# A change to a kernel

A Trainium2 kernel in raw Bass. Each change is traced through the code before it is run; then its result is given, and at the end why.

## The inputs

From the reference program:

~~~python
D_MODEL = 1024
BATCH = 1
SEQ = 512
DEPTH = 2
GRID_W = 64
CTX_LEN = 256
EPS = 1e-6
N_Q_HEADS = 8
N_KV_HEADS = 2
HEAD_DIM = 64
ATTN_WIDTH = N_Q_HEADS * HEAD_DIM
KV_WIDTH = N_KV_HEADS * HEAD_DIM
QKV_WIDTH = ATTN_WIDTH + 2 * KV_WIDTH
Q_BLOCK = 128
ROPE_THETA = 10000.0
CHUNK = 128
GMLP_GROUPS = 4
GMLP_WIDTH = D_MODEL // 4
CONV_WIDTH = D_MODEL // 4
CONV_K = 31
MIX_WIDTH = ATTN_WIDTH + GMLP_WIDTH + CONV_WIDTH
IN_WIDTH = QKV_WIDTH + 2 * GMLP_WIDTH + 2 * CONV_WIDTH
PEER_HEADS = 8
N_KEYS = 128
N_EXPERTS = N_KEYS * N_KEYS
PEER_TOPK = 16
PEER_QDIM = 256
PEER_TOKEN_BLOCK = 128
ALPHA = (2 * DEPTH) ** 0.25
BETA = (8 * DEPTH) ** -0.25
kernel_name = "hybrid_parallel_heads_peer_dit_block"
~~~

The reference program's inputs, by name, type and shape:

~~~text
x: float32 [1, 512, 1024]
c: float32 [1, 1024]
ctx: float32 [1, 256, 1024]
c_ctx: float32 [1024]
w_mod: float32 [2, 1024, 6144]
b_mod: float32 [2, 6144]
w_in: float32 [2, 1024, 1792]
q_norm_g: float32 [2, 64]
k_norm_g: float32 [2, 64]
gmlp_ln_g: float32 [2, 256]
gmlp_ln_b: float32 [2, 256]
gmlp_w_s: float32 [2, 4, 128, 128]
gmlp_b_s: float32 [2, 4, 128]
conv_w_dw: float32 [2, 31, 256]
conv_b_dw: float32 [2, 256]
conv_ln_g: float32 [2, 256]
conv_ln_b: float32 [2, 256]
conv_w_pw: float32 [2, 256, 256]
conv_b_pw: float32 [2, 256]
w_out: float32 [2, 1024, 1024]
ln1_g: float32 [2, 1024]
ln1_b: float32 [2, 1024]
ln2_g: float32 [2, 1024]
ln2_b: float32 [2, 1024]
peer_w_q: float32 [2, 1024, 2048]
peer_sub_keys: float32 [2, 8, 2, 128, 128]
peer_u: float32 [2, 16384, 1024]
peer_v: float32 [2, 16384, 1024]
~~~

## The kernel

This version passes the check below. Parts that the changes do not touch are left out, as marked.

~~~python
from contextlib import ExitStack
import concourse.bass as bass
from concourse import mybir
ALU = mybir.AluOpType
ACT = mybir.ActivationFunctionType
AX_X = mybir.AxisListType.X
F32 = mybir.dt.float32
U32 = mybir.dt.uint32
P = 128
D = 1024
KD = D // P
DEPTH = 2
LAT, CTXL = 512, 256
NLAT, NCTX = LAT // P, CTXL // P
NB = NLAT + NCTX
TOK = LAT + CTXL
EPS = 1e-6
HD = 64
# ... lines 19 to 26 left out
TAPS = 31
PAD = TAPS // 2
PH = 8
NK = 128
TOPK = 16
NEXP = NK * NK
SLOTS = PH * TOPK
# ... lines 34 to 36 left out
BW = 256
OUTC = D // BW
QC = 2 * PH * P // BW
MODS = 6
MG = 4
UR, VR = 6, 8
# ... lines 43 to 50 left out
BLOCKS = [NB, NLAT]
# ... lines 52 to 74 left out
def block_at(layer, place):
    return (place + NLAT) % NB if BLOCKS[layer] == NB else place
# ... lines 77 to 89 left out
class Stage:
    def __init__(self, kind, layer, members, pace, front, base):
        self.kind, self.layer, self.members, self.pace, self.front, self.base = kind, layer, members, pace, front, base
# ... lines 93 to 101 left out
        if kind in "IR":
# ... lines 103 to 109 left out
            g |= {"i_mm": m * n, "i_ev": m * n, "i_qr": q, "i_qn": q, "i_tu": len(self.items), "i_ta": len(self.act_items)}
            if self.full:
                g |= {k: n for k in ("i_vs", "i_vr", "i_vn", "i_yg", "i_gl")}
        if kind == "T":
            g = {"t_end": 1}
            self.slots = 16 if n == NLAT else 12
        if kind == "C":
            g = {k: n for k in ("c_ct", "c_cy", "c_st", "c_rt", "c_cn", "c_si", "c_tr", "c_se")} | {"c_pw": 2, "c_pe": 2}
        if kind == "K":
            g = {"sk_ld": 16, "sk_tr": 4, "sk_ev": 4}
        if kind == "D":
            g = {k: NQ * n for k in ("at_s", "at_max", "at_exp", "at_rcp", "at_nrm", "at_t", "at_tev", "at_pv", "at_oev")}
        if kind == "F":
# ... lines 123 to 129 stand in the diff
    def chunks(self):
        if self.kind == "M":
            return self.c1 - self.c0
        if self.kind in "IR":
            return len(self.kinds)
        return {"F": OUTC, "G": QC}.get(self.kind, 0)
    def plan(self):
        n = self.n
        at = {k: c * n for c, k in enumerate(self.kinds)}
# ... lines 139 to 152 left out
def program():
    base, every, chunks = {}, [], 0
    def one(spec, front):
# ... lines 156 to 159 left out
        for name, count in s.gives.items():
            base[name] = base.get(name, 0) + count
        every.append(s)
        return s
    def part(specs, front):
        return [tuple(one(x, front) for x in spec) if isinstance(spec[0], tuple) else one(spec, front) for spec in specs]
    front, beside = [], []
    for layer in range(DEPTH):
        front.append(part(FRONT[layer], True))
        beside.append(part(BESIDE[layer], False))
    return every, front, beside, base
# ... lines 171 to 177 stand in the diff
        self.earlier = [{n: sum(totals(k)[n] for k in range(layer)) for n in totals(0)} for layer in range(DEPTH)]
    def __getitem__(self, name):
        return self.sems[name]
    def at(self, layer, name, count):
        return self.sems[name], self.earlier[layer][name] + count
    def of(self, stage, name, count):
        return self.sems[name], stage.base.get(name, 0) + count
def build(nc, a, rope_cos, rope_sin, out, debug=None):
    with ExitStack() as ctx:
        def sb(name, shape, dt=F32):
            return ctx.enter_context(nc.sbuf_tensor(name, shape, dt))
        def sem(name):
            return ctx.enter_context(nc.semaphore(name))
        every, front, beside, _ = program()
# ... lines 192 to 203 left out
        ident = sb("ident", [P, P])
# ... lines 205 to 224 left out
        cin = sb("cin", [P, 2, LAT + 2 * PAD])
        QS_AT = 2 * KD * BW
        ROWS_AT = QS_AT + 2 * 3 * P
        LROWS_AT = ROWS_AT + 5 * D
        V_RING = LROWS_AT + 4 * D
        U_RING = V_RING + VR * D
        ARENA = U_RING + UR * D
        arena = sb("arena", [P, ARENA])
        PS = ctx.enter_context(nc.psum_tensor("PS", [P, 8, 512], F32))
        PSf = PS[:, :, :].rearrange("p b n -> p (b n)")
        modd = nc.dram_tensor("modd", (DEPTH, 2, 6 * D), F32).ap()
# ... lines 236 to 260 left out
        w2, qs, frows, lrows, vring, uring = carve(arena, 0, ARENA, [2, KD, BW], [2, 3 * P], [5, D], [4, D], [VR, D], [UR, D])
# ... lines 262 to 274 left out
        modst = hTl[:, :, :].rearrange("p k n -> p (k n)")[:, 0:MODS * BW].rearrange("p (g n) -> p g n", g=MODS)
        bias1, = carve(arena, ROWS_AT, LROWS_AT, [MODS, BW])
        def streams(q):
            return slice(WIN * q, WIN * q + 2)
# ... lines 279 to 297 left out
        def frow(s, i):
            if s.context or s.front:
                return lrows[:, i, :] if i < 4 else (row4 if s.context else row4_1)
            return frows[:, i, :]
# ... lines 302 to 333 left out
        S = Signals({n: sem(n) for n in names})
# ... lines 335 to 339 left out
        for s in every:
            for c in range(s.chunks()):
# ... lines 342 to 349 left out
                loads = 16
                if s.kind in "IR" and s.kinds[c][0] == "q":
                    loads = 64
                value = uses.get((kind, slot), 0) + loads
                uses[(kind, slot)] = value
                place_of[(s.chunk, c)] = (kind, nth, slot, value)
        def chunk_at(s, c):
            kind, _, slot, _ = place_of[(s.chunk, c)]
            return {"pre": wpre, "up": upre}[kind][slot] if kind != "w2" else w2[:, slot, :, :]
        def landed(kind, slot):
            return {"pre": s_wp, "up": s_up, "w2": s_w2}[kind][slot]
        def idle(s):
            for _ in range(s.members[0]):
# ... lines 363 to 368 stand in the diff
            return PS[:, 2:6, 0:KD], PS[:, 6, 0:GROUPS + 2 * (TAPS + 2)], PS[:, 7, :]
        def staged(parts, table, clock):
            for part in parts:
                group = [table[s.kind](s) for s in (part if isinstance(part, tuple) else (part,)) if s.kind != "W"]
                if not isinstance(part, tuple) and part.kind == "W":
                    while clock[0] < part.members[0]:
# ... lines 375 to 388 left out
        def earlier(eng, s, *names):
            for name in names:
                if s.base.get(name, 0):
                    eng.wait_ge(S[name], s.base[name])
        block = ctx.enter_context(nc.Block())
        @block.sync
        def _(sp):
# ... lines 396 to 404 left out
            def chunk(s, c):
# ... lines 406 to 408 left out
                if (kind, slot) in holder:
                    sp.wait_ge(*used(*holder[(kind, slot)]))
                holder[(kind, slot)] = (s, c)
                if s.kind == "M":
# ... lines 413 to 415 left out
                    sp.dma_start(flat_dst, w[:, 2 * part:2 * part + 2, :]).then_inc(ready, 16)
                    return
                if s.kind in "IR":
                    w = a["w_in"][s.layer]
                    k = s.kinds[c]
                    if k[0] == "q":
                        for j in range(2):
                            for g in range(NKV):
                                h = g * REP + 2 * int(k[1]) + j
                                part = slice((j * NKV + g) * HD, (j * NKV + g + 1) * HD)
                                sp.dma_start(dst[:, :, part], w[:, h * HD:(h + 1) * HD].rearrange("(k p) n -> p k n", p=P)).then_inc(ready, 16)
                        return
                    at = {"kv": AW, "u": QKV, "gv": QKV + GW, "a": QKV + 2 * GW, "g": QKV + 2 * GW + CW}[k]
                    sp.dma_start(dst, w[:, at:at + BW].rearrange("(k p) n -> p k n", p=P)).then_inc(ready, 16)
                    return
                src = (a["w_out"] if s.kind == "F" else a["peer_w_q"])[s.layer]
                sp.dma_start(dst, src[:, c * BW:(c + 1) * BW].rearrange("(k p) n -> p k n", p=P)).then_inc(ready, 16)
            def row(dst, src, done):
                sp.dma_start(dst, src.partition_broadcast(P)).then_inc(done, 16)
            def small_weights(s):
                l = s.layer
                ws, rows, bsr = raw0 if s.front else raw1
                for dst, src in ((rows[0:TAPS, :], a["conv_w_dw"][l]), (rows[TAPS:TAPS + 1, :], a["conv_b_dw"][l:l + 1, :]),
                                 (rows[TAPS + 1:TAPS + 2, :], a["conv_b_pw"][l:l + 1, :]), (bsr[0:GROUPS, :], a["gmlp_b_s"][l]),
                                 (ws, a["gmlp_w_s"][l].rearrange("g p q -> p g q")), (wpw, a["conv_w_pw"][l].rearrange("(k p) n -> p k n", p=P))):
                    sp.dma_start(dst, src).then_inc(S["lw_ld"], 16)
# ... lines 442 to 444 left out
            def bias_rows(s):
                if s.layer:
                    earlier(sp, s, "ph_h", "q_s")
                b = a["b_mod"][s.layer].rearrange("(g q n) -> q g n", g=MODS, q=4)
                for q in range(4):
                    sp.dma_start((bias1 if s.layer else bias0)[streams(q), :, :], b[q].partition_broadcast(2)).then_inc(S["b_ld"], 16)
            def store_mod(s):
                sp.wait_ge(*S.of(s, "m_ev", s.gives["m_ev"]))
                lo, hi = s.stored[0], s.stored[-1] + 1
                to = modd[s.layer].rearrange("s (g q n) -> q s g n", g=MODS, q=4)
                for q in range(4):
                    sp.dma_start(to[q][:, lo:hi, :], modst[streams(q), lo:hi, :]).then_inc(S["m_st"], 16)
                sp.wait_ge(*S.of(s, "m_st", s.gives["m_st"]))
            def mixer_rows(s):
# ... lines 459 to 464 stand in the diff
                    mod = {0: 2, 3: 4, 4: 3}.get(i)
                    src = a[("ln1_g", "ln1_b")[i - 1]][s.layer] if mod is None else modd[s.layer, stream, mod * D:(mod + 1) * D]
                    row(frow(s, i), src, S["f_rows"])
            def last_rows(layer):
                streams = 2 if BLOCKS[layer] == NB else 1
                for stream in range(streams):
                    row(lrows[:, stream, :], modd[layer, stream, 5 * D:6 * D], S["l_rows"])
                row(lrows[:, 2, :], a["ln2_g"][layer], S["l_rows"])
                row(lrows[:, 3, :], a["ln2_b"][layer], S["l_rows"])
            def sub_keys(s):
                sp.dma_start(sk, a["peer_sub_keys"][s.layer].rearrange("h s k d -> k (h s) d")).then_inc(S["sk_ld"], 16)
            def flat(parts):
                return [s for part in parts for s in (part if isinstance(part, tuple) else (part,))]
            k0, m0, l0, i0, d0, m1, t0, c0, m2, f0 = flat(front[0])
            g0 = beside[0][0]
            for c in range(WP):
                chunk(m0, c)
            bias_rows(m0)
# ... lines 483 to 486 left out
            chunk(i0, 0)
# ... lines 488 to 503 left out
            for layer in range(DEPTH):
                todo = (flat(front[layer]) if layer else []) + flat(beside[layer][0 if layer else 1:])
                if layer:
                    sp.wait_ge(*S.at(layer - 1, "g_idx", PH * BLOCKS[layer - 1]))
                    sub_keys([s for s in todo if s.kind == "K"][0])
                for s in todo:
                    if s.kind == "L":
                        earlier(sp, s, "ph_h", "i_he", "i_qn")
                        small_weights(s)
                    if s.kind == "M":
                        bias_rows(s)
                    if s.kind == "F" and s.front:
                        sp.wait_ge(*S.at(layer - 1, "g_ud", SLOTS * BLOCKS[layer - 1]))
                    for c in range(s.chunks()):
                        if s.kind == "F" and c == OUTC - 1 and s.front:
                            sp.wait_ge(*S.at(layer - 1, "g_vd", SLOTS * BLOCKS[layer - 1]))
                        if s.kind == "F" and c == 2 and not s.front:
# ... lines 521 to 529 stand in the diff
                    if s.kind == "M":
                        store_mod(s)
            for t in range(NLAT):
                sp.wait_ge(*S.at(DEPTH - 1, "ep", t + 1))
                sp.dma_start(out[0, t * P:(t + 1) * P, :], X[:, t, :]).then_inc(s_out, 16)
            sp.wait_ge(s_out, 16 * NLAT)
        @block.gpsimd
        def _(pool):
# ... lines 538 to 540 left out
            ch(pool.iota(ident[:, :], [[1, P]], base=0, channel_multiplier=-1, allow_small_or_imprecise_dtypes=True))
            pool.iota(iota16[:, :], [[1, TOPK]], base=0, channel_multiplier=0, allow_small_or_imprecise_dtypes=True).then_inc(s_const, 1)
            pool.tensor_scalar(ident[:, :], ident[:, :], 0.0, None, ALU.is_equal).then_inc(s_const, 1)
            pool.memset(spread[:, :], 0.0).then_inc(s_const, 1)
            pool.memset(cin[:, :, :], 0.0).then_inc(s_cin, 1)
            pool.wait_ge(s_wp[0], 16)
            pool.dma_start(X[:, NLAT:NB, :], a["ctx"][0].rearrange("(b p) d -> p b d", p=P)).then_inc(s_loadc, 16)
            pool.wait_ge(S["lw_ev"], 1)
            pool.dma_start(X[:, 0:NLAT, :], a["x"][0].rearrange("(b p) d -> p b d", p=P)).then_inc(s_load0, 16)
            pool.dma_start(cosT[:, :, :, :].rearrange("p b a f -> p b (a f)"), rope_cos.rearrange("(b p) f -> p b f", p=P)).then_inc(s_load0, 16)
            pool.dma_start(sinT[:, :, :, :].rearrange("p b a f -> p b (a f)"), rope_sin.rearrange("(b p) f -> p b f", p=P)).then_inc(s_load0, 16)
            for layer in range(DEPTH):
# ... lines 553 to 565 left out
                def v_rows(g):
                    pair, half = divmod(g, 2)
                    pool.wait_ge(*S.at(layer, "g_ti", pair + 1))
                    for k in range(TOPK):
                        n = g * TOPK + k
                        if n >= VR:
                            pool.wait_ge(*S.at(layer, "g_vd", n - VR + 1))
# ... lines 573 to 592 left out
        def _(act):
            own = Chain(act, c_act)
            def copy(dst, src):
                return act.activation(dst, src, ACT.Copy)
            def root_of(dst, src, done, scale=1.0):
                return act.activation(dst, src, ACT.Sqrt, bias=eps[:, 0:1], scale=scale).then_inc(S[done], 1)
# ... lines 599 to 602 left out
            copy(order4[:, :].rearrange("p (q i) -> p q i", q=4), ident[:, :].rearrange("p (i q) -> p q i", q=4)).then_inc(s_order, 1)
            act.wait_ge(s_cin, 1)
            def small(s):
# ... lines 606 to 609 left out
                copy(modc[:, :, :, :, :].rearrange("p q a k s -> p q (a k s)"), columns).then_inc(S["lw_ev"], 1)
# ... lines 611 to 613 left out
                copy(cols[:, :], taps_at).then_inc(S["lw_ev"], 1)
                act.wait_ge(*S.of(s, "lw_tr", 3))
                copy(wsT, spatial.rearrange("p (g n) -> p g n", g=GROUPS)).then_inc(S["lw_ev"], 1)
                yield
            def projected(s):
                n, ta = s.n, [0]
                earlier(act, s, "t_end", "c_pe", "ph_h", "at_pv", "q_s", "i_tu", "m_st")
                def piece(f):
                    k, j = s.kinds[f // n], f % n
                    t, bank, dst = s.members[j], PS[:, 2 + f % 4, 0:BW], pj(s, s.kinds[f // n], j)
                    act.wait_ge(*S.of(s, "i_mm", f + 1))
                    if f == 0 and s.fresh:
                        act.wait_ge(*S.of(s, "i_tr", n))
                    if k == "kv" or k[0] == "q":
# ... lines 628 to 636 left out
                        ins.then_inc(S["i_ev"], 1)
                        act.wait_ge(*S.of(s, "i_ev", f + 1))
                        root_of(sq[:, j, at:at + heads], sq[:, j, at:at + heads], "i_qr", 1.0 / HD)
                    else:
                        how = {"a": ACT.Copy, "g": ACT.Sigmoid}.get(k, ACT.Gelu_apprx_tanh)
                        act.activation(dst, bank, how).then_inc(S["i_ev"], 1)
                def turned(r):
                    _, _, k, j = s.items[r]
                    t, bank = s.members[j], PS[:, 6 + r % 2, :]
                    act.wait_ge(*S.of(s, "i_tu", r + 1))
# ... lines 647 to 654 left out
                    ins.then_inc(S["i_ta"], 1)
                gv0 = s.first.get("gv")
                for i in range(s.begin, s.slots):
# ... lines 658 to 667 left out
                    if 0 <= i - 2 < n:
                        j, stream = i - 2, int(s.members[i - 2] >= NLAT)
# ... lines 670 to 675 left out
                        ins.then_inc(S["i_he"], 1)
# ... lines 677 to 689 left out
            def convolved(s):
                n = s.n
                _, cy, sT = conv(s)
                for i in range(n + 4):
                    if i < n:
                        act.wait_ge(*S.of(s, "c_ct", i + 1))
                        copy(cy[:, i, :], PS[:, 2 + i % 2, 0:CW]).then_inc(S["c_cy"], 1)
# ... lines 697 to 702 left out
                    if 0 <= i - 3 < n:
                        j = i - 3
                        act.wait_ge(*S.of(s, "c_tr", j + 1))
                        copy(sT[:, :, j * P:(j + 1) * P], PS[:, 4 + j % 2, 0:CW].rearrange("p (k n) -> p k n", k=2)).then_inc(S["c_se"], 1)
                    if i == n + 3:
                        for mo in range(2):
                            at = GROUPS + mo * (TAPS + 2) + TAPS + 1
                            act.wait_ge(*S.of(s, "c_pw", mo + 1))
                            dst = hTl[:, 6 + mo, s.members[0] * P:(s.members[0] + n) * P] if s.members[0] < NLAT else hTc[:, 6 + mo, :]
                            act.activation(dst, PS[:, 6 + mo, 0:n * P], ACT.Identity, bias=cols[:, at:at + 1]).then_inc(S["c_pe"], 1)
                    yield
            def keyed(s):
                for _ in range(6 if s.layer == 0 else 0):
                    yield
                for j in range(4):
                    act.wait_ge(*S.of(s, "sk_tr", j + 1))
                    copy(skT[:, 4 * j:4 * j + 4, :], PS[:, key_bank(s, j), :].rearrange("p (k n) -> p k n", k=4)).then_inc(S["sk_ev"], 1)
                yield
            def attention(s):
# ... lines 722 to 727 left out
                def exponential(u):
# ... lines 729 to 732 left out
                    act.activation(probs[:, u % 3, 0:nk], PSf[:, (2 + 2 * (u % 2)) * 512:(2 + 2 * (u % 2)) * 512 + nk], ACT.Exp,
                                   bias=tiny[:, col:col + 1], scale=SCALE, accum_out=tiny[:, 4 + col:5 + col]).then_inc(S["at_exp"], 1)
# ... lines 735 to 738 left out
                def turned(u):
                    act.wait_ge(*S.of(s, "at_t", u + 1))
                    if u >= 2:
                        act.wait_ge(*S.of(s, "at_pv", u - 1))
                    nk = keys(u)
                    copy(probsT[:, u % 2, 0:nk], PSf[:, 6 * 512:6 * 512 + nk]).then_inc(S["at_tev"], 1)
                def result(u):
                    t, h = units[u]
                    act.wait_ge(*S.of(s, "at_pv", u + 1))
                    half = slice((h % 2) * HD, (h % 2 + 1) * HD)
                    dst = hTl[half, h // 2, t * P:(t + 1) * P] if t < NLAT else hTc[half, h // 2, (t - NLAT) * P:(t - NLAT + 1) * P]
                    copy(dst, PS[half, 3 + 2 * (u % 2), 256:256 + P]).then_inc(S["at_oev"], 1)
                for i in range(count + 6):
                    if 0 <= i - 1 < count:
                        exponential(i - 1)
                    if 0 <= i - 2 < count:
                        scaled(i - 2)
                    if 0 <= i - 3 < count:
                        turned(i - 3)
                    if 0 <= i - 5 < count:
# ... lines 759 to 766 stand in the diff
                            act.wait_ge(*S.of(s, "f_stat", 2 * j + 1 + i - at))
                            root_of(sd[:, t:t + 1], mv[:, t, 1:2], "f_root")
                        if i == at + 3:
                            act.wait_ge(*S.of(s, "ph_tr", j + 1))
                            for half in range(2):
                                copy(hT(slice(4 * half, 4 * half + 4), t), PS[:, 6 + half, :].rearrange("p (k n) -> p k n", k=4)).then_inc(S["ph_hev"], 1)
                    yield
            def queried(s):
                n = s.n
                earlier(act, s, "m_ev", "i_qn")
                def one(hp):
                    act.wait_ge(*S.of(s, "q_mm", hp + 1))
                    if hp >= 2:
                        act.wait_ge(*S.of(s, "q_s", hp - 1))
                    copy(qs[:, hp % 2, 0:n * P], PS[:, 2 + hp % 2, 0:n * P]).then_inc(S["q_ev"], 1)
# ... lines 782 to 794 left out
            for layer in range(DEPTH):
# ... lines 796 to 809 left out
                def embed(pair, half):
                    if half == 0:
                        act.wait_ge(*S.at(layer, "g_wt", pair + 1))
                    if pair:
                        act.wait_ge(*S.at(layer, "g_vd", 2 * TOPK * (pair - 1) + TOPK * (half + 1)))
                    src = turned_w[:, pair % 2, :].rearrange("p (c i) -> p c i", c=4)
# ... lines 816 to 819 left out
                def y_out(p):
                    act.wait_ge(*S.at(layer, "g_vd", (p + 1) * SLOTS))
                    for j in range(2):
                        copy(H2[:, p % H2S, j * 512:(j + 1) * 512], PS[:, j, :]).then_inc(S["g_y"], 1)
                    for j in range(2):
                        act.wait_ge(*S.at(layer, "g_yp", 2 * p + j + 1))
                        copy(H2[:, p % H2S, j * 512:(j + 1) * 512], PS[:, j, :]).then_inc(S["g_yq"], 1)
                def close_root(p):
                    t = block_at(layer, p)
                    act.wait_ge(*S.at(layer, "l_stat", p + 1))
# ... lines 830 to 852 left out
                close_root(BLOCKS[layer] - 1)
                phase_end(act, 2 * layer + 2)
        @block.tensor
        def _(pe):
            def weights(s, c):
                kind, _, slot, value = place_of[(s.chunk, c)]
                pe.wait_ge(landed(kind, slot), value)
                return chunk_at(s, c)
# ... lines 861 to 867 stand in the diff
            def modulations(s):
                if not s.front:
                    psum_free(s)
                n, bank0 = s.c1 - s.c0, 0 if s.front else 2
                for c in range(n + 1):
                    if c < n:
                        w = weights(s, c).rearrange("p k n -> p (k n)").rearrange("p (k n) -> p k n", k=2)
                        g, part = divmod(c, MG)
                        if part == 0 and g >= 2:
                            pe.wait_ge(*S.of(s, "m_ev", g - 1))
                        elif c == 0 and s.front:
                            earlier(pe, s, "m_ev", "lw_ev")
# ... lines 880 to 885 left out
            def small(s):
                columns, taps_at, spatial = small_banks(s)
                ws, rows, bsr = raw0 if s.front else raw1
# ... lines 889 to 911 left out
            def projected(s):
                n = s.n
                def piece(f):
                    c, j = divmod(f, n)
                    w = weights(s, c)
                    pe.wait_ge(*S.of(s, "i_he", j + 1 if s.fresh else 0))
                    if f >= 4:
                        pe.wait_ge(*S.of(s, "i_ev", f - 3))
                    for k in range(KD):
                        mm = pe.matmul(PS[:, 2 + f % 4, 0:BW], hin(s, k, j), w[:, k, :], start=(k == 0), stop=(k == KD - 1))
                    mm.then_inc(S["i_mm"], 1)
                def turn(r):
                    _, _, k, j = s.items[r]
                    bank = PS[:, 6 + r % 2, :]
                    if r == 0:
                        pe.wait_ge(*S.of(s, "i_he", n if s.fresh else 0))
                    if r >= 2:
                        was = s.items[r - 2]
                        if was[2] == "gm":
                            pe.wait_ge(*S.of(s, "i_yg", was[3] + 1))
                        else:
                            pe.wait_ge(*S.of(s, "i_ta", s.act_items.index(was) + 1))
# ... lines 934 to 941 left out
                    else:
                        pe.wait_ge(*S.of(s, "i_yg" if k == "yt" else "i_gl", j + 1))
                        src = pj(s, "u" if k == "yt" else "a", j)
                        for c in range(2):
                            ins = pe.transpose(bank[:, c * P:(c + 1) * P], src[:, c * P:(c + 1) * P], ident[:, :])
                    ins.then_inc(S["i_tu"], 1)
                for i in range(s.begin, s.slots):
                    if i == max(2, s.begin):
                        psum_free(s)
                    if 0 <= i - 2 < n:
                        j = i - 2
                        pe.wait_ge(*S.of(s, "i_h", j + 1))
                        if j:
                            pe.wait_ge(*S.of(s, "i_he", j))
# ... lines 956 to 967 left out
            def convolved(s):
# ... lines 969 to 971 left out
                pe.wait_ge(*S.of(s, "t_end", 0))
                for i in range(n + 4):
                    if i < n:
                        if i >= 2:
                            pe.wait_ge(*S.of(s, "c_cy", i - 1))
# ... lines 977 to 979 left out
                    if 0 <= i - 3 < n:
                        j = i - 3
                        pe.wait_ge(*S.of(s, "c_si", j + 1))
                        if j >= 2:
                            pe.wait_ge(*S.of(s, "c_se", j - 1))
# ... lines 985 to 987 left out
                    if i == n + 3:
                        pe.wait_ge(*S.of(s, "c_se", n))
                        for mo in range(2):
                            for k in range(2):
                                mm = pe.matmul(PS[:, 6 + mo, 0:n * P], wpw[:, k, mo * P:(mo + 1) * P], sT[:, k, 0:n * P], start=(k == 0), stop=(k == 1))
                            mm.then_inc(S["c_pw"], 1)
                    yield
            def keyed(s):
# ... lines 996 to 998 left out
                for hp in range(2 * PH):
                    if s.layer and hp >= PH and hp % 4 == 0:
                        pe.wait_ge(*S.of(s, "sk_ev", hp // 4 - 1))
# ... lines 1002 to 1005 left out
            def attention(s):
# ... lines 1007 to 1010 left out
                def scores(u):
                    t, h = units[u]
                    g, j = h // REP, h % REP
                    if u >= 2:
                        pe.wait_ge(*S.of(s, "at_exp", u - 1))
# ... lines 1016 to 1021 left out
                def turn(u):
                    pe.wait_ge(*S.of(s, "at_nrm", u + 1))
                    if u >= 1:
                        pe.wait_ge(*S.of(s, "at_tev", u))
# ... lines 1026 to 1028 left out
                def values(u, busy):
                    t, h = units[u]
                    g = h // REP
                    pe.wait_ge(*S.of(s, "at_tev", u + 1))
                    if u >= 2:
                        pe.wait_ge(*S.of(s, "at_oev", u - 1))
                    if busy:
                        pe.wait_ge(*S.of(s, "at_exp", u + 3))
# ... lines 1037 to 1040 left out
                    mm.then_inc(S["at_pv"], 1)
# ... lines 1042 to 1049 left out
            def mixed(s):
                n = s.n
                psum_free(s)
                def piece(f):
                    c, j = divmod(f, n)
                    t = block_at(s.layer, s.members[j])
                    w = weights(s, c)
                    if f >= 4:
                        pe.wait_ge(*S.of(s, "fo_ev", f - 3))
# ... lines 1059 to 1070 stand in the diff
                                tr = pe.transpose(PS[:, 6 + k // 4, (k % 4) * P:(k % 4 + 1) * P], H2[:, p % H2S, k * P:(k + 1) * P], ident[:, :])
                            tr.then_inc(S["ph_tr"], 1)
                    yield
            def queried(s):
                n = s.n
                t0 = block_at(s.layer, s.members[0])
                psum_free(s)
                def tokens(k):
                    if t0 < NLAT:
                        return hTl[:, k, t0 * P:(t0 + n) * P]
                    return hTc[:, k, (t0 - NLAT) * P:(t0 - NLAT + n) * P]
                def queries(hp):
                    w = weights(s, hp // 2)
                    if hp >= 2:
                        pe.wait_ge(*S.of(s, "q_ev", hp - 1))
# ... lines 1086 to 1088 left out
                def key_scores(hp):
                    pe.wait_ge(*S.of(s, "q_ev", hp + 1))
                    if hp >= 4:
                        pe.wait_ge(*S.of(s, "q_tk", hp - 3))
                    for j in range(n):
                        mm = pe.matmul(PS[:, 4 + hp % 4, j * P:(j + 1) * P], qs[:, hp % 2, j * P:(j + 1) * P], skT[:, hp, :], start=True, stop=True)
                    mm.then_inc(S["q_s"], 1)
# ... lines 1096 to 1112 left out
            for layer in range(DEPTH):
# ... lines 1114 to 1118 left out
                def sums(g, eighth):
                    pair, half = divmod(g, 2)
# ... lines 1121 to 1127 left out
                    for j in range(2):
                        for c, slot in slots:
# ... lines 1130 to 1132 left out
                            if j == 1:
                                mm.then_inc(S["g_vd"], 1)
                def reorder(p):
                    for j in range(2):
                        pe.wait_ge(*S.at(layer, "g_y", 2 * (p + 1)))
                        pe.matmul(PS[:, j, :], order4[:, :], H2[:, p % H2S, j * 512:(j + 1) * 512], start=True, stop=True).then_inc(S["g_yp"], 1)
# ... lines 1139 to 1141 left out
                for g in range(heads + LAG):
                    clock[0] = g
                    if g >= LAG + PH and g % PH == LAG:
                        pe.wait_ge(*S.at(layer, "g_yq", 2 * ((g - LAG) // PH)))
# ... lines 1146 to 1155 left out
        def _(dve):
# ... lines 1157 to 1172 left out
            def modulations(s):
# ... lines 1174 to 1176 left out
                for i in range(n + 1):
                    if i >= 1 and i % MG == 0:
                        g = i // MG - 1
                        at = s.c0 // MG + g
                        if g == 0:
                            dve.wait_ge(S["b_ld"], 64 * (s.layer + 1))
# ... lines 1183 to 1185 left out
                        ins.then_inc(S["m_ev"], 1)
# ... lines 1187 to 1197 left out
            def projected(s):
                n, at = s.n, s.first
                if s.layer == 0:
                    dve.wait_ge(*((s_loadc, 16) if s.front else (s_load0, 48)))
                def turned_heads(k, j):
# ... lines 1203 to 1206 left out
                    src = pj(s, k, j)[:, 0:heads * HD]
# ... lines 1208 to 1231 left out
                for i in range(s.begin, s.slots):
# ... lines 1233 to 1242 left out
                    if s.full:
                        if 0 <= i - 5 - at["gv"] < n:
                            j = i - 5 - at["gv"]
                            dve.wait_ge(*S.of(s, "i_ev", at["gv"] + j + 1))
# ... lines 1247 to 1256 left out
                        if 0 <= i - 8 - at["gv"] < n:
                            j = i - 8 - at["gv"]
                            r = [x[2:] for x in s.items].index(("gm", j))
                            dve.wait_ge(*S.of(s, "i_tu", r + 1))
# ... lines 1261 to 1263 left out
                            ins.then_inc(S["i_yg"], 1)
                        if 0 <= i - 5 - at["g"] < n:
                            j = i - 5 - at["g"]
                            x = pj(s, "a", j)
                            dve.wait_ge(*S.of(s, "i_ev", at["g"] + j + 1))
                            dve.tensor_tensor(x, x, pj(s, "g", j), ALU.mult).then_inc(S["i_gl"], 1)
                    yield
            def taps(s):
# ... lines 1272 to 1279 left out
                for i in range(s.slots):
                    for tap, c in todo[i * share:(i + 1) * share]:
                        src, acc = cin[:, c, t0 + tap:t0 + tap + n], cacc[:, c, 0:n]
# ... lines 1283 to 1289 left out
                        if (tap, c) == todo[-1]:
                            ins.then_inc(S["t_end"], 1)
# ... lines 1292 to 1294 left out
            def convolved(s):
                n = s.n
                cy = conv(s)[1]
                for i in range(n + 4):
                    if 0 <= i - 1 < n:
                        j = i - 1
                        dve.wait_ge(*S.of(s, "c_cy", j + 1))
# ... lines 1302 to 1316 left out
            def attention(s):
                units = [(t, h) for t in s.members for h in range(NQ)]
                count = len(units)
                def maximum(u):
                    nk = len(keys_of(units[u][0])) * P
                    dve.wait_ge(*S.of(s, "at_s", u + 1))
                    if u >= 4:
                        dve.wait_ge(*S.of(s, "at_exp", u - 3))
# ... lines 1325 to 1329 left out
                def reciprocal(u):
                    dve.wait_ge(*S.of(s, "at_exp", u + 1))
# ... lines 1332 to 1339 left out
            def mixed(s):
# ... lines 1341 to 1347 left out
                    tell(dve.tensor_tensor(tmp, PS[:, 2 + f % 4, 0:BW], frow(s, 0)[:, cs], ALU.mult), s, "fo_ev", f + 1)
                    ch(dve.scalar_tensor_tensor(X[:, t, cs], X[:, t, cs], ALPHA, tmp, ALU.mult, ALU.add))
                def gained(j, p):
# ... lines 1351 to 1353 left out
                    ch(dve.scalar_tensor_tensor(X[:, t, :], X[:, t, :], mv[:, t, 0:1], frow(s, 1), ALU.subtract, ALU.mult))
                    ch(dve.scalar_tensor_tensor(X[:, t, :], X[:, t, :], rstd[:, t:t + 1], frow(s, 2), ALU.mult, ALU.add))
                    tell(statistics(t), s, "f_stat", 2 * j + 2)
                def expert_input(j, p):
                    assert p < H2S or p - H2S in left[s.layer], (s.layer, p)
                    t, h = block_at(s.layer, p), H2[:, p % H2S, :]
                    dve.wait_ge(*S.of(s, "f_root", 2 * j + 2))
                    ch(dve.reciprocal(rstd[:, t:t + 1], sd[:, t:t + 1]))
                    ch(dve.scalar_tensor_tensor(h, X[:, t, :], mv[:, t, 0:1], frow(s, 3), ALU.subtract, ALU.mult))
                    tell(dve.scalar_tensor_tensor(h, h, rstd[:, t:t + 1], frow(s, 4), ALU.mult, ALU.add), s, "ph_h", j + 1)
# ... lines 1364 to 1370 stand in the diff
                    for j, p in enumerate(s.members):
                        at = settled_at(s, j)
                        if i == at:
                            tell(statistics(block_at(s.layer, p)), s, "f_stat", 2 * j + 1)
                        if i == at + 1:
                            gained(j, p)
                        if i == at + 2:
                            expert_input(j, p)
                    yield
            def queried(s):
                n = s.n
                def top_keys(hp):
                    dve.wait_ge(*S.of(s, "q_s", hp + 1))
                    for j, p in enumerate(s.members):
                        assert p < TKS or p - TKS in emptied[s.layer], (s.layer, p)
                        src = PS[:, 4 + hp % 4, j * P:(j + 1) * P]
# ... lines 1387 to 1409 left out
            for layer in range(DEPTH):
# ... lines 1411 to 1419 left out
                def best_pieces(g):
# ... lines 1421 to 1455 left out
                    if h % 2:
                        pair = g // 2
                        if pair >= TKS:
                            dve.wait_ge(*S.at(layer, "g_vd", 2 * TOPK * (pair - TKS + 1)))
# ... lines 1460 to 1478 left out
                        pair = g // 2
                        dve.wait_ge(*S.at(layer, "g_w", g + 1))
                        if pair >= 2:
                            dve.wait_ge(*S.at(layer, "g_e", 2 * (pair - 1)))
                        dve.transpose(turned_w[:, pair % 2, :], wgt[:, (h - 1) * TOPK:(h + 1) * TOPK]).then_inc(S["g_wt"], 1)
                def leave(p):
# ... lines 1485 to 1491 stand in the diff
                    statistics(t).then_inc(S["l_stat"], 1)
                    left[layer].add(p)
                def settle(p):
                    t = block_at(layer, p)
                    dve.wait_ge(*S.at(layer, "l_root", p + 1))
                    ch(dve.reciprocal(rstd[:, t:t + 1], sd[:, t:t + 1]))
                    ch(dve.scalar_tensor_tensor(X[:, t, :], X[:, t, :], mv[:, t, 0:1], lrows[:, 2, :], ALU.subtract, ALU.mult))
                    dve.scalar_tensor_tensor(X[:, t, :], X[:, t, :], rstd[:, t:t + 1], lrows[:, 3, :], ALU.mult, ALU.add).then_inc(S["ep"], 1)
                    dve.wait_ge(*S.at(layer, "ep", p + 1))
# ... lines 1501 to 1530 left out
def rope_tables():
    import numpy as np
    grid = 64
    half = HD // 4
# ... lines 1535 to 1558 left out
~~~

## The check

Each version is built for the chip and then run in the instruction-level simulator with its race detector on. The run must end, and the outputs must be finite and agree with the reference within bounds. A version can fail by a data race, a semaphore race, a deadlock, NaN or inf, wrong values, a read of memory that it has not written, or a refusal by the build. The simulator fills memory that was never written with NaN and refuses most reads of bytes that still belong to an earlier tile. The race detector takes semaphore waits and drains, with what follows from them, as order. Queue order serves between TensorE's matmuls and transposes, except in the row-tile case below; on another engine it does not order a compute instruction's write after an earlier compute instruction's read, whatever the distance. It also counts as data races, when nothing orders them, two engines on one PSUM bank and 32-partition quadrant, reads included; two matmuls from different row tiles of one tiling mode into one bank and quadrant; and two Pool instructions in which different Q7 cores both read or both write the same 16 partitions, the cores being counted from each operand's start partition. A wait on an engine's compute instruction covers its earlier compute instructions. Most reads of SBUF or PSUM bytes last written under another tensor's name are refused, padding included.

## Change 1, to the kernel above

~~~diff
--- before.py
+++ after.py
@@ -123,7 +123,11 @@
             g = {"fo_mm": OUTC * n, "fo_ev": OUTC * n, "f_stat": 2 * n, "f_root": 2 * n, "ph_h": n, "ph_tr": n, "ph_hev": 2 * n}
             self.context = layer == 0 and members[0] < NCTX
             self.loads = not self.context or members[0] == 0
-            g["f_rows"] = 80 if self.loads else 0
+            self.spreads = self.loads and not front
+            self.closing = layer == 0 and members[0] == 2 or layer == 1 and members[0] == 1
+            self.rows = (5 + (4 - layer if self.closing else 0)) if self.loads else 0
+            g["f_rows"] = 16 * self.rows
+            g |= {"f_bm": 2 * self.rows, "f_bc": 2 * self.rows} if self.spreads else {}
         if kind == "G":
             g = {k: 2 * PH for k in ("q_mm", "q_ev", "q_s", "q_tk")}
         self.gives = g
@@ -171,7 +175,7 @@
 def totals(layer):
     n = BLOCKS[layer]
     return {"g_idx": PH * n, "g_ud": SLOTS * n, "g_gel": PH * n, "g_w": PH * n, "g_best": PH * n, "g_ti": PAIRS * n, "g_wt": PAIRS * n, "g_e": PH * n,
-            "g_vd": SLOTS * n, "g_y": 2 * n, "g_yp": 2 * n, "g_yq": 2 * n, "l_stat": n, "l_root": n, "ep": n, "l_rows": 64 if n == NB else 48}
+            "g_vd": SLOTS * n, "g_y": 2 * n, "g_yp": 2 * n, "g_yq": 2 * n, "l_stat": n, "l_root": n, "ep": n}
 class Signals:
     def __init__(self, sems):
         self.sems = sems
@@ -363,6 +367,14 @@
                 yield
         def key_bank(s, j):
             return j % 2 if s.layer else 4 + j
+        def thin_rows(i0, i1):
+            return cin[i0:i1, :, PAD:PAD + LAT]
+        def wide_row(s, i):
+            return frow(s, i) if i < 5 else lrows[:, i - 5 + int(s.layer and i > 5), :]
+        def rows_in(s, i):
+            if not s.spreads:
+                return ()
+            return {0: (0,), 1: (1,), 2: (3,), 3: (2,), 4: (4,), 5: (5, 6), 6: (7, 8)}.get(i, ())
         def small_banks(s):
             if s.front:
                 return PS[:, 0:4, 0:KD], PS[:, 0, P:P + GROUPS + 2 * (TAPS + 2)], PS[:, 1, :]
@@ -459,6 +471,35 @@
                 if s.front:
                     earlier(sp, s, "i_tu", "i_mm", "ph_h")
                 else:
+                    earlier(sp, s, "t_end", "f_bm")
+                stream = int(block_at(s.layer, s.members[0]) >= NLAT)
+                mods, gains = {0: (stream, 2), 3: (stream, 4), 4: (stream, 3), 5: (0, 5)}, {1: "ln1_g", 2: "ln1_b"}
+                if s.layer == 0:
+                    mods[6] = (1, 5)
+                gains |= {s.rows - 2: "ln2_g", s.rows - 1: "ln2_b"} if s.closing else {}
+                for i in range(s.rows):
+                    src = a[gains[i]][s.layer:s.layer + 1, :] if i in gains else modd[s.layer, mods[i][0]:mods[i][0] + 1, mods[i][1] * D:(mods[i][1] + 1) * D]
+                    if s.front:
+                        row(frow(s, i), src[0], S["f_rows"])
+                    else:
+                        sp.dma_start(thin_rows(i, i + 1), src.rearrange("o (h n) -> o h n", h=2)).then_inc(S["f_rows"], 16)
+            def bias_rows(s):
+                if s.layer:
+                    earlier(sp, s, "ph_h", "q_s")
+                b = a["b_mod"][s.layer].rearrange("(g q n) -> q g n", g=MODS, q=4)
+                for q in range(4):
+                    sp.dma_start((bias1 if s.layer else bias0)[streams(q), :, :], b[q].partition_broadcast(2)).then_inc(S["b_ld"], 16)
+            def store_mod(s):
+                sp.wait_ge(*S.of(s, "m_ev", s.gives["m_ev"]))
+                lo, hi = s.stored[0], s.stored[-1] + 1
+                to = modd[s.layer].rearrange("s (g q n) -> q s g n", g=MODS, q=4)
+                for q in range(4):
+                    sp.dma_start(to[q][:, lo:hi, :], modst[streams(q), lo:hi, :]).then_inc(S["m_st"], 16)
+                sp.wait_ge(*S.of(s, "m_st", s.gives["m_st"]))
+            def mixer_rows(s):
+                if s.front:
+                    earlier(sp, s, "i_tu", "i_mm", "ph_h")
+                else:
                     earlier(sp, s, "at_pv", "ph_h", "c_pe", "i_tu")
                 stream = int(block_at(s.layer, s.members[0]) >= NLAT)
                 for i in range(5):
@@ -521,9 +562,6 @@
                             if s.loads:
                                 mixer_rows(s)
                         chunk(s, c)
-                    if s.kind == "F" and not s.front and s.members[0] == (1 if layer else 2):
-                        earlier(sp, s, "c_pe", "ph_h")
-                        last_rows(layer)
                     if s.kind == "F" and s.front:
                         sp.wait_ge(*S.at(layer - 1, "ep", BLOCKS[layer - 1]))
                         mixer_rows(s)
@@ -759,8 +797,16 @@
                         result(i - 5)
                     yield
             def mixed(s):
-                n = s.n
+                n, spread_rows = s.n, 0
+                if s.spreads:
+                    earlier(act, s, "c_pw", "at_pv", "ph_h", "i_tu")
                 for i in range(mixed_slots(s)):
+                    for r in rows_in(s, i):
+                        if r < s.rows:
+                            for half in range(2):
+                                spread_rows += 1
+                                act.wait_ge(*S.of(s, "f_bm", spread_rows))
+                                copy(wide_row(s, r)[:, half * 512:(half + 1) * 512], PS[:, 6 + half, :]).then_inc(S["f_bc"], 1)
                     for j, p in enumerate(s.members):
                         t, at = block_at(s.layer, p), settled_at(s, j)
                         if i in (at, at + 1):
@@ -861,7 +907,7 @@
             def psum_free(s):
                 if not s.front:
                     earlier(pe, s, "lw_ev")
-                earlier(pe, s, "m_ev", "i_he", "i_ev", "i_ta", "i_yg", "c_cy", "c_se", "c_pe", "sk_ev", "at_exp", "at_tev", "at_oev", "fo_ev", "ph_hev", "q_ev", "q_tk")
+                earlier(pe, s, "m_ev", "i_he", "i_ev", "i_ta", "i_yg", "c_cy", "c_se", "c_pe", "sk_ev", "at_exp", "at_tev", "at_oev", "fo_ev", "ph_hev", "f_bc", "q_ev", "q_tk")
             pe.wait_ge(s_const, 3)
             pe.wait_ge(s_order, 1)
             pe.wait_ge(s_cond, 1)
@@ -1059,12 +1105,25 @@
                     for k in range(KD):
                         mm = pe.matmul(PS[:, 2 + f % 4, 0:BW], hT(k, t), w[:, k, :], start=(k == 0), stop=(k == KD - 1))
                     mm.then_inc(S["fo_mm"], 1)
+                spread_rows = 0
                 for i in range(mixed_slots(s)):
+                    for r in rows_in(s, i):
+                        if r < s.rows:
+                            if spread_rows == 0:
+                                pe.wait_ge(*S.of(s, "f_rows", 16 * s.rows))
+                            for half in range(2):
+                                if spread_rows >= 2:
+                                    pe.wait_ge(*S.of(s, "f_bc", spread_rows - 1))
+                                pe.matmul(PS[:, 6 + half, :], ident[0:s.rows, r:r + 1].to_broadcast([s.rows, P]), thin_rows(0, s.rows)[:, half, :],
+                                          start=True, stop=True).then_inc(S["f_bm"], 1)
+                                spread_rows += 1
                     if i < OUTC * n:
                         piece(i)
                     for j, p in enumerate(s.members):
                         if i == settled_at(s, j) + 3:
                             pe.wait_ge(*S.of(s, "ph_h", j + 1))
+                            if s.spreads:
+                                pe.wait_ge(*S.of(s, "f_bc", 2 * s.rows))
                             if j:
                                 pe.wait_ge(*S.of(s, "ph_hev", 2 * j))
                             for k in range(KD):
@@ -1364,7 +1423,10 @@
                 earlier(dve, s, "q_s")
                 for i in range(mixed_slots(s)):
                     if i == 1 and s.loads:
-                        dve.wait_ge(*S.of(s, "f_rows", 80))
+                        dve.wait_ge(*(S.of(s, "f_bc", 2) if s.spreads else S.of(s, "f_rows", 80)))
+                    if i == 5 and s.loads:
+                        if s.spreads:
+                            dve.wait_ge(*S.of(s, "f_bc", 10))
                         ch(dve.tensor_scalar(frow(s, 3), frow(s, 3), 1.0, None, ALU.add))
                     if 0 <= i - 1 < OUTC * n:
                         piece(i - 1)
@@ -1485,7 +1547,8 @@
                     t, y = block_at(layer, p), H2[:, p % H2S, :]
                     s = int(t >= NLAT)
                     if p == 0:
-                        dve.wait_ge(*S.at(layer, "l_rows", totals(layer)["l_rows"]))
+                        closing = [s for s in every if s.kind == "F" and s.layer == layer and s.closing][0]
+                        dve.wait_ge(*S.of(closing, "f_bc", 2 * closing.rows))
                     dve.wait_ge(*S.at(layer, "g_yq", 2 * (p + 1)))
                     ch(dve.tensor_tensor(y, y, lrows[:, s, :], ALU.mult))
                     ch(dve.scalar_tensor_tensor(X[:, t, :], X[:, t, :], ALPHA, y, ALU.mult, ALU.add))
~~~

### Trace

1. The hunks, in order.
- Stage F: adds `spreads`, `closing`, `rows`. `f_rows` becomes 16·rows. New counts `f_bm`, `f_bc` = 2·rows for spreading stages.
- `totals`: drops `l_rows`.
- New helpers: `thin_rows` (a view of `cin`, columns 15 to 526), `wide_row` (`frow` or `lrows`), `rows_in` (slot to row map).
- SP hunk at line 459: inserted into the middle of `mixer_rows`. It gives that function a new tail, then adds definitions of `bias_rows`, `store_mod` and `mixer_rows`.
- SP loop: removes the `last_rows(layer)` call and its `earlier(sp, s, "c_pe", "ph_h")`.
- ACT `mixed`: waits on `f_bm`, copies PSUM banks 6 and 7 to `wide_row`, increments `f_bc`.
- `psum_free`: adds `f_bc`.
- PE `mixed`: waits `f_rows` ≥ base + 16·rows, then runs selector matmuls from `thin_rows` into banks 6 and 7. The `ph_tr` transposes wait on `f_bc`.
- DVE `mixed`: waits on `f_bc` at i = 1 and i = 5. The `+1.0` on `frow(s, 3)` moves to i = 5.
- DVE `leave`: waits on the closing stage's `f_bc` in place of `l_rows`.

2. Which `mixer_rows` does SP run? The file after the SP hunk reads as follows.
- First comes `def mixer_rows(s):`, with the context lines `if s.front: earlier(...)` and `else:`, then the added `earlier(sp, s, "t_end", "f_bm")` and the loop `for i in range(s.rows)` that writes `thin_rows(i, i + 1)`.
- Then come the added `def bias_rows` and `def store_mod`. Both match the printed originals line for line, so they change nothing.
- Then comes an added `def mixer_rows(s):` with `if s.front:` / `else:`. It continues into the old context lines `earlier(sp, s, "at_pv", "ph_h", "c_pe", "i_tu")`, `stream = ...`, `for i in range(5):`, and the printed body ending in `row(frow(s, i), src, S["f_rows"])`.

All definitions sit in the same scope, before any call. The later binding replaces the earlier one. Every call therefore runs the old body: five broadcast DMAs into `frow(s, 0..4)`, each `.then_inc(done, 16)`, which makes 80 per call. The thin-row body is never executed.

3. Counts on `f_rows`, promised against issued. `rows = (5 + (4 - layer if closing else 0)) if loads else 0`. `NCTX` = 2, so in layer 0 `context` holds for `members[0] < 2`.
- Layer 0, `members[0] == 0`: context, loads, not closing. rows = 5, promised 80, issued 80.
- Layer 0, `members[0] == 1`, if it exists: context, `loads` false, rows = 0.
- Layer 0, `members[0] == 2`: not context, loads, closing. rows = 9, promised 144, issued 80.
- Layer 1, `members[0] == 1`: closing. rows = 8, promised 128, issued 80.

`FRONT` and `BESIDE` are left out. The removed block tested `not s.front and s.members[0] == (1 if layer else 2)` and supplied the `l_rows` that the passing code waited on. The closing stages therefore exist in both layers and are not front, so `spreads` is true for them.

4. Base of the layer-0 closing stage. `program()` builds `front[0]`, then `beside[0]`. `f0` in `front[0]` gives at most 80. Each earlier loading F stage that is not closing gives 80 and gets 80. The base B therefore equals the increments issued before this stage. After this stage's `mixer_rows`, called at `c == 2`, the semaphore stands at B + 80.

5. PE wait. At i = 0, `rows_in` gives `(0,)` and `spread_rows == 0`, so PE executes `pe.wait_ge(*S.of(s, "f_rows", 16 * s.rows))`, that is B + 144. This precedes `piece(0)` of the stage in PE's program. The shortfall is 64, and only a later `mixer_rows` call can add to `f_rows`.

6. Can SP reach a later call while PE is blocked? SP issues chunks 2 and 3 of the stage after `mixer_rows`. In `chunk`, `if (kind, slot) in holder: sp.wait_ge(*used(*holder[(kind, slot)]))` holds a load until the slot's previous chunk has been consumed. `w2` is carved as `[2, KD, BW]`, two slots, and an F stage has `OUTC` = 4 chunks. If the stage streams through `w2`, chunk 2 waits for chunk 0 to be used, which needs this stage's `fo_mm`. PE never issues it. The lines that pick the buffer kind are left out, so a second closure is checked.

Any later non-front `mixer_rows` starts with `earlier(sp, s, "at_pv", "ph_h", ...)`. Its `ph_h` base includes the n increments of the closing stage. Those come from DVE's `expert_input`, behind DVE's `f_bc` ≥ base + 2 at i = 1. That needs ACT's copies, which wait on `f_bm`, which PE increments only after the blocked wait. A later front call waits on `"ph_h"` too, and on `ep` of layer 0, which is behind `leave` and its `f_bc` wait. The cycle runs PE (`f_rows`) → SP (`ph_h`) → DVE (`f_bc`) → ACT (`f_bm`) → PE. No schedule supplies the missing 64.

7. Is a spreading stage with rows = 5 met earlier? Such a stage would pass its wait at base + 80. PE would read `cin[0:5, ...]`, which holds the Pool memset or convolution input, so the bytes are written. ACT would then overwrite the `frow` rows that the DMAs filled, ordered through `f_rows` → `f_bm`. That gives wrong values.

In layer 0 the candidates are limited. `members[0] == 0` is `f0` if the context starts there, and `f0` is front, so it does not spread. `members[0] == 1` has no loads. The first non-front loading stage in place order is then `members[0] == 2`, the closing one. The stage table is left out, but the member order points to the closing stage being first, and its matmuls never start.

8. Build legality of the new operands.
- The stationary operand `ident[0:s.rows, r:r + 1].to_broadcast([s.rows, P])` is fp32 SBUF from partition 0, with K = 9, M = 128 and a zero step in the free dimension. The Trainium skill does not say whether a zero column step is accepted, so a refusal remains possible and unproven.
- The moving operand `thin_rows(0, 9)[:, half, :]` is [9, 512], starting at element 15, which is 4-byte aligned. The output is one full bank of 512 fp32.
- `wide_row` for layer 0 with i = 5..8 gives `lrows` 0..3. For layer 1, i = 5, 6, 7 gives 0, 2, 3. All are inside `[4, D]`.
- The `names` list is left out. If it is not derived from `gives`, `S["f_bm"]` fails at build.
- `last_rows` still names `l_rows` but is no longer called.
- In `leave`, the comprehension's `s` has its own scope and leaves `s = int(t >= NLAT)` intact.

9. Remaining accesses.
- ACT's new `earlier(act, s, "c_pw", "at_pv", "ph_h", "i_tu")` names only earlier stages.
- For `f0`, DVE waits on `f_rows` 80 at i = 1 and adds 1.0 at i = 5 on the same queue after that wait.
- The transposes into banks 6 and 7 wait on `f_bc` 2·rows, which covers ACT's reads, though the closing stage never gets there.

10. Weighing. The shadowed definition leaves `f_rows` at B + 80 against PE's wait for B + 144, and step 6 closes the cycle on every schedule. Ranked below it are a possible build refusal of the broadcast stationary operand or a missing semaphore name, and a possible race on `cin` from an earlier spreading stage. Neither is shown by printed lines. The forecast is a deadlock at the first layer-0 closing F stage.

Verdict before the run: it deadlocks (chance of passing: 2 in 100).

### Result

The version deadlocked.

~~~text
DeadlockException: Deadlock detected!
simulate(): machine quiescent with 52 timeline(s) still parked — deadlock:
  core 0 I-11827: parked on SemWait { wait: SyncWait { sync_type: semaphore, id: 214, ant_name: Some("f_bm"), wait_mode: sem_ge_imm, wait_value: Some(1), wait_reg: None }, receive_overhead_ns: 8 }
  core 0 I-16431: parked on SemWait { wait: SyncWait { sync_type: semaphore, id: 209, ant_name: Some("f_rows"), wait_mode: sem_ge_imm, wait_value: Some(224), wait_reg: None }, receive_overhead_ns: 29 }
[cut]
~~~

## Trying a fix

Steps 2 to 6 found it. In the cut message, I-16431 is PE's `f_rows` wait: 80 from `f0` plus 16·9 gives 224, while the old body yields 160. I-11827 is ACT's first `f_bm` wait. The repair must let the thin-row `mixer_rows` stand as the last definition.

~~~diff
--- before.py
+++ after.py
@@ -484,27 +484,4 @@
                     else:
                         sp.dma_start(thin_rows(i, i + 1), src.rearrange("o (h n) -> o h n", h=2)).then_inc(S["f_rows"], 16)
-            def bias_rows(s):
-                if s.layer:
-                    earlier(sp, s, "ph_h", "q_s")
-                b = a["b_mod"][s.layer].rearrange("(g q n) -> q g n", g=MODS, q=4)
-                for q in range(4):
-                    sp.dma_start((bias1 if s.layer else bias0)[streams(q), :, :], b[q].partition_broadcast(2)).then_inc(S["b_ld"], 16)
-            def store_mod(s):
-                sp.wait_ge(*S.of(s, "m_ev", s.gives["m_ev"]))
-                lo, hi = s.stored[0], s.stored[-1] + 1
-                to = modd[s.layer].rearrange("s (g q n) -> q s g n", g=MODS, q=4)
-                for q in range(4):
-                    sp.dma_start(to[q][:, lo:hi, :], modst[streams(q), lo:hi, :]).then_inc(S["m_st"], 16)
-                sp.wait_ge(*S.of(s, "m_st", s.gives["m_st"]))
-            def mixer_rows(s):
-                if s.front:
-                    earlier(sp, s, "i_tu", "i_mm", "ph_h")
-                else:
-                    earlier(sp, s, "at_pv", "ph_h", "c_pe", "i_tu")
-                stream = int(block_at(s.layer, s.members[0]) >= NLAT)
-                for i in range(5):
-                    mod = {0: 2, 3: 4, 4: 3}.get(i)
-                    src = a[("ln1_g", "ln1_b")[i - 1]][s.layer] if mod is None else modd[s.layer, stream, mod * D:(mod + 1) * D]
-                    row(frow(s, i), src, S["f_rows"])
             def last_rows(layer):
                 streams = 2 if BLOCKS[layer] == NB else 1
~~~

With one `mixer_rows` left, the closing stages issue 9 and 8 row loads, so `f_rows` reaches its promised 144 and 128, and `f_bm` and `f_bc` follow. Front stages still issue 80. The build already accepted the broadcast operand. The remaining risk is a race or stale values now that `cin` and `lrows` are really rewritten: a tap stage after the loads, in the omitted stage table, would read them. The printed waits look sufficient. Chance of passing: 85 in 100.

The patched version passed the check.

The run confirms that one definition of `mixer_rows`, the thin-row one, is enough; the patched version was not run on a chip. The patch cures the fault, adds no wait and gives up no part of the change. The forecast's worry about a tap stage after the loads was a guess at the left-out stage table, and the check found neither a race nor wrong values there. A tap stage would in any case read `cin` and not `lrows`. `last_rows`, which nothing printed calls any longer, still names the dropped `l_rows` and could go too.

## Why change 1 failed

Python binds a function name to the last `def` run in its scope, so a body placed above an older one of the same name is dead by the time SP calls it. A wait for at least a count then passes only if the issued increments reach the promise. Before the change, five rows at 16 met a promise of 80.

A chip would hang too: the Trainium skill's "Debugging Trainium Hangs" names unsatisfiable semaphore waits as a cause.

The trace in hindsight. Steps 2 to 6 decided the case, and they hold. Steps 3, 6 and 7 rested in part on left-out lines: the stage tables and the buffer kind. The wait on `f_bm` 1 settles step 7: no spreading stage ran its matmuls earlier. The version built, so step 8's doubts on the broadcast stationary operand and on `names` are settled for the builder. The `cin` race of step 10 could not arise in the failing run, since no selector matmul ran; the patched version runs those matmuls and no race was reported. Its `earlier(sp, s, "t_end", "f_bm")` holds SP's DMA writes into `cin` behind earlier reads of it.

To carry over. When an edit rewrites a helper whose instructions raise a semaphore, or changes the count promised for that semaphore, check which definition of the helper's name is bound when it is called, and recount its increments against every wait derived from the promise.
